# A change to a kernel

A Trainium2 kernel in Tile. Each change is traced through the code before it is run; then its result is given, and at the end why.

## The inputs

From the reference program:

~~~python
D_MODEL = 2048
BATCH = 1
SEQ = 512
DEPTH = 1
CTX_LEN = 256
GRID_W = 64
HEAD_DIM = 128
DA_HEADS = 8
DA_HALF = HEAD_DIM // 2
MLA_HEADS = 8
MLA_NOPE = 128
MLA_ROPE = 64
MLA_V = 128
Q_RANK = 384
KV_RANK = 256
ROPE_DIM = 64
ROPE_BASE = 10000.0
D_FF = 5632
CONV_W = 3
N_MOD = 6
EPS = 1e-6
Q_BLOCK = 128
DA_WIDTH = DA_HEADS * HEAD_DIM
MLA_WIDTH = MLA_HEADS * MLA_V
MIX_WIDTH = DA_WIDTH + MLA_WIDTH
MLA_QK = MLA_NOPE + MLA_ROPE
IN_WIDTH = 3 * DA_WIDTH + Q_RANK + KV_RANK + MLA_ROPE
DA_SCALE = 1.0 / math.sqrt(DA_HALF)
MLA_SCALE = 1.0 / math.sqrt(MLA_QK)
kernel_name = "hybrid_diffattn_mla_convffn_dit_layer"
_drawn_inputs = setup_inputs
def setup_inputs(seed: int = 0) -> dict:
    key = jax.random.key(seed)
    ks = jax.random.split(key, 24)
    f32 = jnp.float32
    def nrm(k, shape, fan_in, gain=1.0):
        return (gain * fan_in ** -0.5) * jax.random.normal(k, shape, f32)
    def gain(k, shape):
        return 1.0 + 0.05 * jax.random.normal(k, shape, f32)
    L = DEPTH
    return {
        "x": jax.random.normal(ks[0], (BATCH, SEQ, D_MODEL), f32),
        "c": jax.random.normal(ks[1], (BATCH, D_MODEL), f32),
        "ctx": jax.random.normal(ks[2], (BATCH, CTX_LEN, D_MODEL), f32),
        "c_ctx": jax.random.normal(ks[3], (D_MODEL,), f32),
        "w_ada": nrm(ks[4], (L, D_MODEL, N_MOD * D_MODEL), D_MODEL, 0.5),
        "b_ada": 0.02 * jax.random.normal(ks[5], (L, N_MOD * D_MODEL), f32),
        "norm1_w": gain(ks[6], (L, D_MODEL)),
        "w_in": nrm(ks[7], (L, D_MODEL, IN_WIDTH), D_MODEL),
        "q_norm_w": gain(ks[8], (L, Q_RANK)),
        "kv_norm_w": gain(ks[9], (L, KV_RANK)),
        "w_uq": nrm(ks[10], (L, Q_RANK, MLA_HEADS * MLA_QK), Q_RANK),
        "w_ukv": nrm(ks[11], (L, KV_RANK, MLA_HEADS * (MLA_NOPE + MLA_V)), KV_RANK),
        "lambda_q1": 0.1 * jax.random.normal(ks[12], (L, DA_HALF), f32),
        "lambda_k1": 0.1 * jax.random.normal(ks[13], (L, DA_HALF), f32),
        "lambda_q2": 0.1 * jax.random.normal(ks[14], (L, DA_HALF), f32),
        "lambda_k2": 0.1 * jax.random.normal(ks[15], (L, DA_HALF), f32),
        "subln_w": gain(ks[16], (L, HEAD_DIM)),
        "w_o": nrm(ks[17], (L, MIX_WIDTH, D_MODEL), MIX_WIDTH),
        "norm2_w": gain(ks[18], (L, D_MODEL)),
        "w_up": nrm(ks[19], (L, D_MODEL, 2 * D_FF), D_MODEL),
        "conv_w": nrm(ks[20], (L, CONV_W, D_FF), CONV_W),
        "conv_b": 0.02 * jax.random.normal(ks[21], (L, D_FF), f32),
        "w_down": nrm(ks[22], (L, D_FF, D_MODEL), D_FF),
        "final_w": gain(ks[23], (D_MODEL,)),
    }
def setup_inputs(seed=0):
    import zlib
    import numpy as np
    out = dict(_drawn_inputs(seed))
    spreads = {}
    factors = {'norm1_w': 8.0,
     'q_norm_w': 8.0,
     'kv_norm_w': 8.0,
     'w_uq': 3.329,
     'lambda_q1': 7.862,
     'lambda_k1': 3.184,
     'lambda_q2': 64.0,
     'lambda_k2': 7.039,
     'subln_w': 6.104,
     'norm2_w': 3.615,
     'conv_b': 8.0}
    for name, (base, spread) in spreads.items():
        noise = np.random.default_rng([zlib.crc32(name.encode()), seed]).standard_normal(out[name].shape)
        drawn = base * np.exp(spread * noise) if base else spread * noise
        out[name] = __import__('jax').numpy.asarray(drawn.astype(out[name].dtype))
    for name, factor in factors.items():
        out[name] = (out[name] * factor).astype(out[name].dtype)
    return out
~~~

## The kernel

This version passes the check below.

~~~python
import math
from contextlib import ExitStack
import concourse.bass as bass
import concourse.tile as tile
from concourse import mybir
from concourse.masks import make_identity
from concourse._compat import with_exitstack
F32 = mybir.dt.float32
F32R = mybir.dt.float32r
BF16 = mybir.dt.bfloat16
AF = mybir.ActivationFunctionType
ALU = mybir.AluOpType
AX = mybir.AxisListType
PSUM = bass.MemoryType.PSUM
P = 128
D = 2048
KT = D // P
T = 512
C = 256
TT = T + C
GRID_W = 64
NH = 8
QR, KVR = 384, 256
DFF = 5632
NFT = DFF // P
EPS = 1e-6
LAMBDA_INIT = 0.2
DA_SCALE = 1.0 / math.sqrt(64)
MLA_SCALE = 1.0 / math.sqrt(192)
NKEY = TT // P
NQT = T // P
FC = 4
NFC = NFT // FC
NPRE = 2
_SMALL = [("b_ada", 96), ("n1", 16), ("n2", 16), ("fw", 16), ("qn", 3), ("kvn", 2), ("sub", 1),
          ("cw", 3 * NFT), ("cb", NFT), ("lam", 256), ("cc", 2 * KT)]
OFF = {}
_o = 0
for _n, _w in _SMALL:
    OFF[_n] = _o
    _o += _w
NSMALL = _o
@with_exitstack
def layer_kernel(ctx: ExitStack, tc: tile.TileContext, small, rope, c_row, cc_row, x_t, ctx_t, ada, ada_k,
                 w_g0, w_f, w_v, w_uqn, w_uqr, w_ukv, w_o, w_up0, w_up, w_dn, out_t):
    nc = tc.nc
    pe, ve, sc, gp = nc.tensor, nc.vector, nc.scalar, nc.gpsimd
    cst = ctx.enter_context(tc.tile_pool(name="cst", bufs=1))
    dram = ctx.enter_context(tc.tile_pool(name="dram", bufs=1, space=bass.MemoryType.DRAM))
    ps_s = ctx.enter_context(tc.tile_pool(name="ps_s", bufs=2, space=PSUM))
    ps_b = tc.alloc_tile_pool(name="ps_b", bufs=4, space=PSUM)
    wp = ctx.enter_context(tc.tile_pool(name="wp", bufs=3))
    n = [0]
    def nm(s):
        n[0] += 1
        return f"{s}{n[0]}"
    def s_tile():
        return ps_s.tile([P, 1024], F32, tag="s", name=nm("s"))
    def b_tile(tag="b", bufs=4):
        return ps_b.tile([P, 512], F32, tag=tag, name=nm(tag), bufs=bufs)
    def split(dst_h, dst_l, src, scale=None):
        if scale is None:
            sc.copy(dst_h, src)
            ve.tensor_tensor(dst_l, src, dst_h.bitcast(F32), op=ALU.subtract)
        else:
            sc.mul(dst_h, src, scale)
            ve.scalar_tensor_tensor(out=dst_l, in0=src, scalar=scale, in1=dst_h.bitcast(F32),
                                    op0=ALU.mult, op1=ALU.subtract)
    def wblock(src, cols=1024):
        raw = wp.tile([P, 1024], F32, tag="wr", name=nm("wr"))
        nc.sync.dma_start(raw[:, :cols], src)
        hi = wp.tile([P, 1024], F32R, tag="wh", name=nm("wh"))
        lo = wp.tile([P, 1024], F32R, tag="wl", name=nm("wl"))
        split(hi[:, :cols], lo[:, :cols], raw[:, :cols])
        return hi, lo
    def split_tiles(pool, tags, shape, bufs, src, scale=None):
        hl = [pool.tile(shape, F32R, tag=g, name=nm(g), bufs=bufs) for g in tags]
        split(hl[0], hl[1], src, scale)
        return hl
    def mm3(out, st, mv, start, stop, skip=False):
        kw = {"skip_group_check": True} if skip else {}
        pe.matmul(out, st[0], mv[0], start=start, stop=False, **kw)
        pe.matmul(out, st[0], mv[1], start=False, stop=False, **kw)
        pe.matmul(out, st[1], mv[0], start=False, stop=stop, **kw)
    sm = ctx.enter_context(tc.tile_pool(name="sm", bufs=1))
    smt = cst.tile([P, NSMALL], F32, name="smt")
    nc.sync.dma_start(smt, small)
    def col(name, j=0):
        o = OFF[name] + j
        return smt[:, o:o + 1]
    ropet = cst.tile([P, 2, T], F32, name="ropet")
    ident = cst.tile([P, P], F32, name="ident")
    make_identity(nc, ident)
    ones32 = cst.tile([P, P], F32, name="ones32")
    ve.memset(ones32, 1.0)
    epst = cst.tile([P, 1], F32, name="epst")
    ve.memset(epst, EPS)
    modx = cst.tile([P, 96], F32, name="modx")
    modc = cst.tile([P, 16], F32, name="modc")
    a1 = cst.tile([P, 2 * KT], F32, name="a1")
    b1 = cst.tile([P, KT], F32, name="b1")
    a2 = cst.tile([P, KT], F32, name="a2")
    neglam = cst.tile([P, 1], F32, name="neglam")
    subs = cst.tile([P, 1], F32, name="subs")
    silu_c = dram.tile([1, D], F32, name="silu_c")
    q0_d = dram.tile([2, P, T], F32, name="q0_d")
    cq_d = [dram.tile([2, P, T], F32, name=f"cq_d{i}") for i in range(3)]
    ckv_d = [dram.tile([2, P, TT], F32, name=f"ckv_d{i}") for i in range(2)]
    o_d = [dram.tile([P, T], F32, name=f"o_d{h}") for h in range(NH)]
    kr_d = dram.tile([2, P, TT], F32, name="kr_d")
    k_d = [dram.tile([2, P, TT], F32, name=f"k_d{h}") for h in range(NH)]
    v_d = [dram.tile([4, P, 2, NKEY, P], F32, name=f"v_d{i}") for i in range(2)]
    def apply_rope(out, ps, tmp):
        t2 = tmp()
        ve.tensor_tensor(out, ps, ropet[:, 0, :], op=ALU.mult)
        ve.stream_shuffle(t2, ps, mask=[i ^ 16 for i in range(32)])
        ve.tensor_tensor(t2, t2, ropet[:, 1, :], op=ALU.mult)
        ve.tensor_tensor(out, out, t2, op=ALU.add)
    def exp_ln_tables():
        tc.keep_in_program_order(sc.preload_act_table_set("natural_log_exp_and_others"))
    def rstd(out, ssq, dim, t1, t2):
        sc.activation(out, ssq, AF.Ln, bias=epst, scale=1.0 / dim)
        sc.activation(out, out, AF.Exp, scale=-0.5)
        ve.tensor_scalar(out=t1, in0=ssq, scalar1=1.0 / dim, scalar2=EPS, op0=ALU.mult, op1=ALU.add)
        ve.scalar_tensor_tensor(out=t2, in0=out, scalar=-0.5, in1=out, op0=ALU.mult, op1=ALU.mult)
        ve.tensor_tensor(t2, t2, t1, op=ALU.mult)
        ve.scalar_tensor_tensor(out=out, in0=t2, scalar=1.5, in1=out, op0=ALU.add, op1=ALU.mult)
    def gemv(pool, j, srcs, bufs=2):
        w = pool.tile([P, D], F32, tag="ada", name=nm("ada"), bufs=bufs)
        nc.sync.dma_start(w, ada[j])
        for i, (vec, dst) in enumerate(srcs):
            junk = w if i == len(srcs) - 1 else pool.tile([P, D], BF16, tag="junk", name=nm("junk"), bufs=1)
            ve.tensor_tensor_reduce(out=junk, in0=w, in1=vec, op0=ALU.mult, op1=ALU.add, scale=1.0,
                                    scalar=col("b_ada", j), accum_out=dst[:, j:j + 1])
    ap_ = tc.alloc_tile_pool(name="ap", bufs=32, side="right")
    def a2k(dt=F32):
        return ap_.tile([P, 512], dt, tag="a2k", name=nm("a2k"))
    hcp = tc.alloc_tile_pool(name="hcp", bufs=17)
    def c2k(dt=F32):
        return hcp.tile([P, 512], dt, tag="c2k", name=nm("c2k"))
    st = tc.alloc_tile_pool(name="st", bufs=1, reuse_waits="tile")
    cb = st.tile([P, D], F32, name="cb")
    ccb = st.tile([P, D], F32, name="ccb")
    ccol = smt[:, OFF["cc"]:OFF["cc"] + 2 * KT]
    sc.activation(ccol, ccol, AF.Silu)
    ve.tensor_scalar(out=b1, in0=smt[:, OFF["b_ada"] + 16:OFF["b_ada"] + 32], scalar1=1.0, scalar2=None, op0=ALU.add)
    sqs = st.tile([P, TT], F32, name="sqs")
    g0b = [b_tile() for _ in range(4)]
    acc = g0b[3]
    xs, cs = [], []
    def load_x(kt):
        xt = a2k()
        nc.sync.dma_start(xt, x_t[kt])
        xs.append(xt)
        if kt % 2 == 0:
            ct = c2k()
            nc.sync.dma_start(ct, ctx_t[kt // 2])
            cs.append(ct)
        sq = sqs if kt == 0 else st.tile([P, TT], F32, tag="h", name=nm("sq"), bufs=2)
        sc.square(sq[:, :T], xt)
        sc.square(sq[:, T:], cs[-1][:, (kt % 2) * C:(kt % 2 + 1) * C])
        if kt:
            ve.tensor_tensor(sqs, sqs, sq, op=ALU.add)
    def modulation(g):
        for i in range(2):
            gemv(st, 2 * g + i, [(cb, modx), (ccb, modc)])
        for hf in range(2):
            wk = st.tile([P, 8, 2 * P], F32, tag="adak", name=nm("adak"), bufs=2)
            nc.sync.dma_start(wk, ada_k[g, hf])
            for j in range(8):
                kt = hf * 8 + j
                pe.matmul(acc[:2, :2 * P], ccol[:, 2 * kt:2 * kt + 2], wk[:, j], start=kt == 0, stop=kt == KT - 1)
        row = st.tile([P, TT], F32, tag="h", name=nm("row"), bufs=2)[:2, :2 * P]
        sc.copy(row, acc[:2, :2 * P])
        for i in range(2):
            kt = 2 * g + i
            o = 2 * P + 2 * i
            pe.transpose(acc[:, o:o + 2], row[:, i * P:(i + 1) * P], ident[:2, :2])
            ve.tensor_scalar(out=a1[:, 2 * kt:2 * kt + 2], in0=acc[:, o:o + 2], scalar1=b1[:, kt:kt + 1],
                             scalar2=col("n1", kt), op0=ALU.add, op1=ALU.mult)
    for kt in range(KT):
        load_x(kt)
    for row, wide in ((c_row, cb), (cc_row, ccb)):
        nc.sync.dma_start(wide[0:1], row)
        sc.activation(wide[0:1], wide[0:1], AF.Silu)
        if wide is cb:
            nc.sync.dma_start(silu_c, cb[0:1])
        for j in range(0, D, 512):
            t = b_tile()
            pe.matmul(t, ones32[0:1], wide[0:1, j:j + 512], start=True, stop=True)
            sc.copy(wide[:, j:j + 512], t)
    ssq = s_tile()
    for c0, c1 in ((0, T), (T, TT)):
        pe.matmul(ssq[:, c0:c1], ones32, sqs[:, c0:c1], start=True, stop=True)
    exp_ln_tables()
    rinv = st.tile([P, TT], F32, name="rinv")
    nt2 = st.tile([P, TT], F32, tag="h", name="nt2", bufs=2)
    with tc.high_priority():
        rstd(rinv, ssq[:, :TT], D, sqs, nt2)
    for g in range(NPRE):
        modulation(g)
    nc.sync.dma_start(ropet, rope)
    lt = cst.tile([P, 64], F32, name="lt")
    ls = cst.tile([P, 2], F32, name="ls")
    for i in range(2):
        o = OFF["lam"] + 128 * i
        ve.tensor_tensor_reduce(out=lt, in0=smt[:, o:o + 64], in1=smt[:, o + 64:o + 128], op0=ALU.mult,
                                op1=ALU.add, scale=1.0, scalar=0.0, accum_out=ls[:, i:i + 1])
    tc.keep_in_program_order(sc.activation(ls, ls, AF.Exp))
    ve.tensor_tensor(neglam, ls[:, 1:2], ls[:, 0:1], op=ALU.subtract)
    ve.tensor_scalar(out=neglam, in0=neglam, scalar1=-LAMBDA_INIT, scalar2=None, op0=ALU.add)
    ve.tensor_scalar(out=subs, in0=col("sub"), scalar1=1.0 - LAMBDA_INIT, scalar2=None, op0=ALU.mult)
    hx, hc = [], []
    g0s = [s_tile(), s_tile()]
    lat0 = [g0s[0][:, :512], g0s[0][:, 512:], g0s[1][:, :512], g0s[1][:, 512:], g0b[0]]
    ctx0 = [g0b[1][:, :C], g0b[1][:, C:], g0b[2][:, :C], g0b[2][:, C:]]
    for kt in range(KT):
        with tc.high_priority():
            xt = xs[kt]
            ve.tensor_tensor(xt, xt, rinv[:, :T], op=ALU.mult)
            h = st.tile([P, TT], F32, tag="h", name=nm("h"), bufs=2)
            sc.activation(h[:, :T], xt, AF.Identity, scale=a1[:, 2 * kt:2 * kt + 1], bias=modx[:, kt:kt + 1])
            hh, hl = a2k(F32R), a2k(F32R)
            split(hh, hl, h[:, :T])
            hx.append((hh, hl))
            ct = cs[kt // 2][:, (kt % 2) * C:(kt % 2 + 1) * C]
            if kt % 2 == 0:
                chh, chl = c2k(F32R), c2k(F32R)
            o = (kt % 2) * C
            ve.tensor_tensor(ct, ct, rinv[:, T:], op=ALU.mult)
            sc.activation(h[:, T:], ct, AF.Identity, scale=a1[:, 2 * kt + 1:2 * kt + 2], bias=modc[:, kt:kt + 1])
            split(chh[:, o:o + C], chl[:, o:o + C], h[:, T:])
            hc.append((chh[:, o:o + C], chl[:, o:o + C]))
            wh, wl = wblock(w_g0[kt], 640)
        for f in range(5):
            w = (wh[:, f * P:(f + 1) * P], wl[:, f * P:(f + 1) * P])
            mm3(lat0[f], w, hx[kt], kt == 0, kt == KT - 1)
            if f < 4:
                mm3(ctx0[f], w, hc[kt], kt == 0 and f % 2 == 0, kt == KT - 1, skip=True)
        if kt % 2 == 0 and kt // 2 + NPRE < KT // 2:
            modulation(kt // 2 + NPRE)
    st.release()
    kv = tc.alloc_tile_pool(name="kv", bufs=1, reuse_waits="tile")
    cb = kv.tile([P, D], F32, name="cb1")
    nc.sync.dma_start(cb, silu_c.to_broadcast([P, D]))
    gv = iter([64 + i for i in range(16)] + [48 + i for i in range(16)])
    def next_gemv(pool, count):
        for _ in range(count):
            j = next(gv, None)
            if j is not None:
                gemv(pool, j, [(cb, modx)])
    lo, hi = slice(0, 64), slice(64, 128)
    def rtmp():
        return kv.tile([P, T], F32, tag="rt", name=nm("rt"), bufs=2)
    def keys(dst, lat, co):
        k = rtmp()
        apply_rope(k, lat, rtmp)
        kh, kl = (kv.tile([P, TT], F32R, tag=g, name=nm(g), bufs=2) for g in ("kh", "kl"))
        split(kh[:, :T], kl[:, :T], k)
        split(kh[:, T:], kl[:, T:], co)
        put(dst, (kh, kl))
    def put(dst, hl):
        for i in range(2):
            nc.sync.dma_start(dst[i], hl[i].bitcast(F32))
    def stacked_queries(pool, q, scale, bufs=2):
        qs = [pool.tile([P, T], F32R, tag=f"qs{i}", name=nm("qs"), bufs=bufs) for i in range(2)]
        for i, (r, o) in enumerate(((lo, hi), (hi, lo))):
            sc.mul(qs[i][r], q[r], scale)
            ve.scalar_tensor_tensor(out=qs[i][o], in0=q[r], scalar=scale, in1=qs[i][r].bitcast(F32),
                                    op0=ALU.mult, op1=ALU.subtract)
        return qs
    def latent_norm(tiles, width, dim, wname, dst):
        s = s_tile()
        cuts = [(0, T)] if width == T else [(0, T), (T, width)]
        for i, t in enumerate(tiles):
            q = kv.tile([P, TT], F32, tag="nq", name=nm("nq"), bufs=1)
            sc.square(q[:, :width], t)
            for c0, c1 in cuts:
                pe.matmul(s[:, c0:c1], ones32, q[:, c0:c1], start=i == 0, stop=i == len(tiles) - 1)
        r, t1 = (kv.tile([P, TT], F32, tag=g, name=nm(g), bufs=1) for g in ("nr", "n1"))
        t2 = kv.tile([P, TT], F32, tag="nq", name=nm("n2"), bufs=1)
        rstd(r[:, :width], s[:, :width], dim, t1[:, :width], t2[:, :width])
        for i, t in enumerate(tiles):
            ve.scalar_tensor_tensor(out=t, in0=t, scalar=col(wname, i), in1=r[:, :width], op0=ALU.mult, op1=ALU.mult)
            hl = [kv.tile([P, TT], F32R, tag=g, name=nm(g), bufs=2)[:, :width] for g in ("kh", "kl")]
            split(hl[0], hl[1], t)
            put(dst[i], hl)
    ckv = []
    for i in range(2):
        t = kv.tile([P, TT], F32, tag="lt", name=nm("ckv"), bufs=3)
        sc.copy(t[:, :T], lat0[i])
        sc.copy(t[:, T:], ctx0[i])
        ckv.append(t)
    keys(k_d[0], lat0[2], ctx0[2])
    keys(k_d[1], lat0[3], ctx0[3])
    q = rtmp()
    apply_rope(q, lat0[4], rtmp)
    put(q0_d, stacked_queries(kv, q, DA_SCALE, 1))
    def feature(f, lat, ctxo):
        for hf in range(2):
            wh, wl = wblock(w_f[f, hf])
            for j in range(8):
                kt = hf * 8 + j
                w = (wh[:, j * P:(j + 1) * P], wl[:, j * P:(j + 1) * P])
                mm3(lat, w, hx[kt], kt == 0, kt == KT - 1)
                if ctxo is not None:
                    mm3(ctxo, w, hc[kt], kt == 0, kt == KT - 1)
    latent_norm(ckv, TT, KVR, "kvn", ckv_d)
    for f in range(7):
        lat, co = b_tile(), s_tile()
        feature(f, lat, co[:, :C])
        keys(k_d[f + 2] if f < 6 else kr_d, lat, co[:, :C])
        next_gemv(kv, 3)
    cq = []
    for i in range(3):
        lat = b_tile()
        feature(14 + i, lat, None)
        t = kv.tile([P, TT], F32, tag="lt", name=nm("cq"), bufs=3)[:, :T]
        sc.copy(t, lat)
        cq.append(t)
        next_gemv(kv, 2)
    latent_norm(cq, T, QR, "qn", cq_d)
    for half in range(2):
        s0, s1, b0, b1_ = s_tile(), s_tile(), b_tile(), b_tile()
        vo = [s0[:, :512], s0[:, 512:], s1[:, :512], s1[:, 512:], b0, b1_]
        for kb in range(8):
            wh, wl = wblock(w_v[half, kb])
            for j in range(2):
                kt = kb * 2 + j
                w = (wh[:, j * 512:(j + 1) * 512], wl[:, j * 512:(j + 1) * 512])
                for t in range(NKEY):
                    src, o = (hx[kt], t * P) if t < 4 else (hc[kt], (t - 4) * P)
                    mm3(vo[t], (src[0][:, o:o + P], src[1][:, o:o + P]), w, kt == 0, kt == KT - 1)
            next_gemv(kv, 1)
        for t in range(NKEY):
            for i, g in enumerate(split_tiles(kv, ("kh", "kl"), [P, 4, P], 2, vo[t].rearrange("p (h d) -> p h d", h=4))):
                nc.sync.dma_start(v_d[half][:, :, i, t].rearrange("h p d -> p h d"), g.bitcast(F32))
    kv.release()
    hcp.release()
    ps_b.release()
    ps_b = tc.alloc_tile_pool(name="ps_a", bufs=1, space=PSUM)
    def scores_softmax(mms, pool, tag, bufs, l):
        s = s_tile()
        for c0, c1 in ((0, T), (T, TT)):
            for i, (a, b) in enumerate(mms):
                pe.matmul(s[:, c0:c1], a, b[:, c0:c1], start=i == 0, stop=i == len(mms) - 1)
        m = sm.tile([P, 1], F32, tag="m", name=nm("m"), bufs=4)
        ve.tensor_reduce(out=m, in_=s[:, :TT], axis=AX.X, op=ALU.max, negate=True)
        p = pool.tile([P, TT], F32, tag=tag, name=nm(tag), bufs=bufs)
        sc.activation(p, s[:, :TT], AF.Exp, bias=m, accum_out=l)
        return p
    def weighted_values(pool, ws, v, dst, last=False):
        po = b_tile("po", 1)
        for kt in range(NKEY):
            pt = b_tile("f", 2) if last and kt % 3 else b_tile("pt", 1)
            for qt in range(NQT):
                pe.transpose(pt[:, qt * P:(qt + 1) * P], ws[qt][:, kt * P:(kt + 1) * P], ident)
            wth, wtl = split_tiles(pool, ("wth", "wtl"), [P, T], 2, pt)
            mm3(po, v(kt), (wth, wtl), kt == 0, kt == NKEY - 1)
        sc.copy(dst, po)
    da = tc.alloc_tile_pool(name="da", bufs=1, reuse_waits="tile")
    def da_rtmp():
        return da.tile([P, T], F32, tag="rt", name=nm("rt"), bufs=2)
    def da_queries(h):
        if h == 0:
            qs = [da.tile([P, T], F32R, tag=f"qs{i}", name=nm("qs"), bufs=2) for i in range(2)]
            for i in range(2):
                nc.sync.dma_start(qs[i].bitcast(F32), q0_d[i])
            return qs
        lat = b_tile("f", 2)
        feature(6 + h, lat, None)
        q = da_rtmp()
        apply_rope(q, lat, da_rtmp)
        return stacked_queries(da, q, DA_SCALE)
    def da_head(h, qs):
        ks = da.tile([P, 2, TT], F32R, tag="ks", name=nm("ks"), bufs=2)
        kl = da.tile([P, TT], F32R, tag="kl", name=nm("kl"), bufs=2)
        for r in (lo, hi):
            nc.sync.dma_start(ks[r].bitcast(F32), k_d[h][0].rearrange("(i p) n -> p i n", i=2))
        nc.sync.dma_start(kl.bitcast(F32), k_d[h][1])
        v = da.tile([P, 2, NKEY, P], F32R, tag="v", name=nm("v"), bufs=2)
        nc.sync.dma_start(v.bitcast(F32), v_d[h // 4][h % 4])
        ws = []
        for qt in range(NQT):
            c = slice(qt * P, (qt + 1) * P)
            l = sm.tile([P, 2], F32, tag="l", name=nm("l"), bufs=4)
            ps = [scores_softmax([(qs[i][:, c], ks[:, i]), (qs[i][r, c], kl[r])], da, f"p{i}", (8, 3)[i], l[:, i:i + 1])
                  for i, r in enumerate((lo, hi))]
            rl = sm.tile([P, 2], F32, tag="rl", name=nm("rl"), bufs=4)
            ve.reciprocal(rl, l)
            gp.tensor_scalar(out=ps[1], in0=ps[1], scalar1=rl[:, 1:2], scalar2=neglam, op0=ALU.mult, op1=ALU.mult)
            ve.scalar_tensor_tensor(out=ps[0], in0=ps[0], scalar=rl[:, 0:1], in1=ps[1], op0=ALU.mult, op1=ALU.add)
            ws.append(ps[0])
        o = da.tile([P, T], F32, tag="o", name=nm("o"), bufs=2)
        weighted_values(da, ws, lambda kt: (v[:, 0, kt], v[:, 1, kt]), o)
        nc.sync.dma_start(o_d[h], o)
    for h in range(NH):
        da_head(h, da_queries(h))
    da.release()
    ap_.release()
    bp = ctx.enter_context(tc.tile_pool(name="bp", bufs=16))
    def b2k(dt=F32):
        return bp.tile([P, 512], dt, tag="b2k", name=nm("b2k"))
    oraw = [None] * 16
    mc = tc.alloc_tile_pool(name="mc", bufs=1, side="right", reuse_waits="tile")
    def latents(src, width):
        hl = [mc.tile([P, width], F32R, name=nm("cn")) for _ in range(2)]
        for i in range(2):
            nc.sync.dma_start(hl[i].bitcast(F32), src[i])
        return hl
    cqn = [latents(d, T) for d in cq_d]
    ckvn = [latents(d, TT) for d in ckv_d]
    krh, krl = latents(kr_d, TT)
    ml = tc.alloc_tile_pool(name="ml", bufs=1, side="right", reuse_waits="tile")
    def latent_pair(pr):
        wh, wl = wblock(w_uqr[pr], 384)
        po = b_tile("f", 2)
        for j in range(3):
            mm3(po, (wh[:, j * P:(j + 1) * P], wl[:, j * P:(j + 1) * P]), cqn[j], j == 0, j == 2)
        qr = ml.tile([P, T], F32, tag="qr", name=nm("qr"), bufs=1)
        apply_rope(qr, po, lambda: ml.tile([P, T], F32, tag="rt", name=nm("rt"), bufs=2))
        qs = stacked_queries(ml, qr, MLA_SCALE)
        qn, kn, vs = [], [], []
        qw = wblock(w_uqn[pr], 768)
        kw = wblock(w_ukv[pr])
        def queries_keys(i):
            po = b_tile("f", 2)
            for j in range(3):
                o = i * 384 + j * P
                mm3(po, [w[:, o:o + P] for w in qw], cqn[j], j == 0, j == 2)
            qn.append(split_tiles(ml, ("qnh", "qnl"), [P, T], 2, po, MLA_SCALE))
            t = [ml.tile([P, TT], F32R, tag=g, name=nm(g), bufs=2) for g in ("knh", "knl")]
            for c0, c1 in ((0, T), (T, TT)):
                po = b_tile("f", 2)[:, :c1 - c0]
                for j in range(2):
                    o = i * 256 + j * P
                    mm3(po, [w[:, o:o + P] for w in kw], [c[:, c0:c1] for c in ckvn[j]], j == 0, j == 1)
                split(t[0][:, c0:c1], t[1][:, c0:c1], po)
            kn.append(t)
        queries_keys(0)
        for t in range(NKEY):
            po = b_tile("f", 2)[:, :256]
            for j in range(2):
                o = 512 + j * 256
                mm3(po, [c[:, t * P:(t + 1) * P] for c in ckvn[j]], [w[:, o:o + 256] for w in kw], j == 0, j == 1)
            vs.append(split_tiles(ml, ("mvh", "mvl"), [P, 256], 12, po))
        queries_keys(1)
        return qs, qn, kn, vs
    def sub_norm(h):
        q, rs, t1, t2 = (ml.tile([P, T], F32, tag=g, name=nm(g), bufs=1) for g in ("sq", "sr", "s1", "s2"))
        oraw[h] = b2k()
        nc.sync.dma_start(oraw[h], o_d[h])
        sc.square(q, oraw[h])
        po = b_tile("f", 2)
        pe.matmul(po, ones32, q, start=True, stop=True)
        rstd(rs, po, P, t1, t2)
        ve.scalar_tensor_tensor(out=oraw[h], in0=oraw[h], scalar=subs, in1=rs, op0=ALU.mult, op1=ALU.mult)
    nxt = latent_pair(0)
    for h in range(NH):
        i = h % 2
        if i == 0:
            qs, qn, kn, vs = nxt
        r = slice(64 * i, 64 * i + 64)
        ws = []
        for qt in range(NQT):
            c = slice(qt * P, (qt + 1) * P)
            l = sm.tile([P, 1], F32, tag="ml", name=nm("ml"), bufs=4)
            p = scores_softmax([(qn[i][0][:, c], kn[i][0]), (qn[i][0][:, c], kn[i][1]), (qn[i][1][:, c], kn[i][0]),
                                (qs[i][:, c], krh), (qs[i][r, c], krl[r])], ml, "w", 8, l)
            ve.reciprocal(l, l)
            ve.tensor_scalar(out=p, in0=p, scalar1=l, scalar2=None, op0=ALU.mult)
            ws.append(p)
        if i == 0 and h + 2 < NH:
            nxt = latent_pair(h // 2 + 1)
        sub_norm(h)
        oraw[8 + h] = b2k()
        weighted_values(ml, ws, lambda kt: [v[:, i * P:(i + 1) * P] for v in vs[kt]], oraw[8 + h], h == NH - 1)
    ml.release()
    mc.release()
    ps_b.release()
    ps_b = ctx.enter_context(tc.tile_pool(name="ps_c", bufs=4, space=PSUM))
    ap_ = tc.alloc_tile_pool(name="ap2", bufs=32, side="right", reuse_waits="tile")
    wo = tc.alloc_tile_pool(name="wo", bufs=1, reuse_waits="tile")
    cb = wo.tile([P, D], F32, name="cb2")
    nc.sync.dma_start(cb, silu_c.to_broadcast([P, D]))
    osp = []
    for h in range(16):
        hl = a2k(F32R), a2k(F32R)
        split(hl[0], hl[1], oraw[h])
        osp.append(hl)
    def add_square(pool, ss, x, first):
        if first:
            sc.square(ss, x)
        else:
            q = pool.tile([P, T], F32, tag="sq", name=nm("sq"), bufs=2)[:, :x.shape[1]]
            sc.square(q, x)
            gp.tensor_tensor(out=ss, in0=ss, in1=q, op=ALU.add)
    def token_norm(pool, ss, last):
        n = ss.shape[1]
        po = b_tile()[:, :n]
        pe.matmul(po, ones32, ss, start=True, stop=False)
        for i, x in enumerate(last):
            q = pool.tile([P, T], F32, tag="sq", name=nm("sq"), bufs=2)[:, :n]
            sc.square(q, x)
            pe.matmul(po, ones32, q, start=False, stop=i == len(last) - 1)
        r, t1, t2 = (pool.tile([P, T], F32, tag=g, name=nm(g), bufs=1)[:, :n] for g in ("nr", "n1", "n2"))
        rstd(r, po, D, t1, t2)
        return r
    x1, ss = [], wo.tile([P, T], F32, name="ss")
    gv = iter([32 + i for i in range(16)])
    for g in range(4):
        if g % 2:
            outs = [b_tile() for _ in range(4)]
        else:
            s0, s1 = s_tile(), s_tile()
            outs = [s0[:, :512], s0[:, 512:], s1[:, :512], s1[:, 512:]]
        for kb in range(8):
            next_gemv(wo, 2)
            wh, wl = wblock(w_o[g, kb])
            order = [(j, i) for j in range(2) for i in range(4)]
            for j, i in sorted(order, key=lambda t: t[1]) if kb == 7 else order:
                kt, o = kb * 2 + j, j * 512 + i * P
                mm3(outs[i], (wh[:, o:o + P], wl[:, o:o + P]), osp[kt], kt == 0, kt == 15)
        for i in range(4):
            dt = g * 4 + i
            xr = wo.tile([P, T], F32, tag="xr", name=nm("xr"), bufs=3)
            nc.sync.dma_start(xr, x_t[dt])
            x = b2k()
            ve.scalar_tensor_tensor(out=x, in0=outs[i], scalar=modx[:, 32 + dt:33 + dt], in1=xr,
                                    op0=ALU.mult, op1=ALU.add)
            x1.append(x)
            if g < 3:
                add_square(wo, ss, x, dt == 0)
    for dt in range(KT):
        ve.scalar_tensor_tensor(out=a2[:, dt:dt + 1], in0=modx[:, 64 + dt:65 + dt], scalar=1.0,
                                in1=col("n2", dt), op0=ALU.add, op1=ALU.mult)
    r = token_norm(wo, ss, x1[12:])
    hx = []
    for dt in range(KT):
        t = wo.tile([P, T], F32, tag="xr", name=nm("xn"), bufs=3)
        ve.tensor_tensor(t, x1[dt], r, op=ALU.mult)
        h = wo.tile([P, T], F32, tag="h", name=nm("h"), bufs=2)
        sc.activation(h, t, AF.Identity, scale=a2[:, dt:dt + 1], bias=modx[:, 48 + dt:49 + dt])
        hl = a2k(F32R), a2k(F32R)
        split(hl[0], hl[1], h)
        hx.append(hl)
    wo.release()
    ff = tc.alloc_tile_pool(name="ff", bufs=1, reuse_waits="tile")
    cb = ff.tile([P, D], F32, name="cb3")
    nc.sync.dma_start(cb, silu_c.to_broadcast([P, D]))
    def first_pair():
        ss_ = [s_tile(), s_tile()]
        for kb in range(8):
            wh, wl = wblock(w_up0[kb])
            for j in range(2):
                kt = kb * 2 + j
                for i in range(4):
                    o = j * 512 + i * P
                    mm3(ss_[i // 2][:, (i % 2) * 512:(i % 2 + 1) * 512], (wh[:, o:o + P], wl[:, o:o + P]), hx[kt],
                        kt == 0, kt == KT - 1)
        return [activate(ft, s) for ft, s in enumerate(ss_)]
    def up(ft):
        s = s_tile()
        for i in range(2):
            o = s[:, i * 512:(i + 1) * 512]
            for hf in range(2):
                wh, wl = wblock(w_up[ft - 2, i, hf])
                for j in range(8):
                    kt = hf * 8 + j
                    mm3(o, (wh[:, j * P:(j + 1) * P], wl[:, j * P:(j + 1) * P]), hx[kt], kt == 0, kt == KT - 1)
        return activate(ft, s)
    def activate(ft, s):
        g, u = s[:, :512], s[:, 512:]
        t = ff.tile([P, T], F32, tag="t", name=nm("t"), bufs=2)
        sc.activation(t, g, AF.Identity, scale=col("cw", NFT + ft), bias=col("cb", ft))
        ve.scalar_tensor_tensor(out=t[:, 1:], in0=g[:, :T - 1], scalar=col("cw", ft), in1=t[:, 1:],
                                op0=ALU.mult, op1=ALU.add)
        ve.scalar_tensor_tensor(out=t[:, :T - 1], in0=g[:, 1:], scalar=col("cw", 2 * NFT + ft), in1=t[:, :T - 1],
                                op0=ALU.mult, op1=ALU.add)
        sc.activation(t, t, AF.Silu)
        a = ff.tile([P, T], F32, tag="sq", name=nm("a"), bufs=2)
        ve.tensor_tensor(a, t, u, op=ALU.mult)
        hl = [ff.tile([P, T], F32R, tag=g_, name=nm(g_), bufs=6) for g_ in ("ah", "al")]
        split(hl[0], hl[1], a)
        return hl
    def down(c, acts, ts=slice(0, T), then=None):
        for dp in range(8):
            wh, wl = wblock(w_dn[c, dp])
            for i in range(2):
                dt = dp * 2 + i
                po = b_tile()[:, :ts.stop - ts.start]
                for f in range(FC):
                    o = f * 256 + i * P
                    mm3(po, (wh[:, o:o + P], wl[:, o:o + P]), [a[:, ts] for a in acts[f]], f == 0, f == FC - 1)
                ve.scalar_tensor_tensor(out=x1[dt][:, ts], in0=po, scalar=modx[:, 80 + dt:81 + dt],
                                        in1=x1[dt][:, ts], op0=ALU.mult, op1=ALU.add)
                if then:
                    then(dt)
    for i in range(16):
        gemv(ff, 80 + i, [(cb, modx)])
    acts = first_pair() + [up(ft) for ft in range(2, FC)]
    for c in range(1, NFC):
        nxt = [up(c * FC + f) for f in range(FC)]
        down(c - 1, acts)
        acts = nxt
    norms = []
    for th in range(2):
        ts = slice(th * 256, (th + 1) * 256)
        ss = ff.tile([P, 256], F32, tag="ss", name=nm("ss"), bufs=2)
        down(NFC - 1, acts, ts, lambda dt: add_square(ff, ss, x1[dt][:, ts], dt == 0) if dt < 12 else None)
        norms.append(ss)
    exp_ln_tables()
    for th in range(2):
        ts = slice(th * 256, (th + 1) * 256)
        r = token_norm(ff, norms[th], [x[:, ts] for x in x1[12:]])
        for dt in range(KT):
            y = a2k()[:, :256]
            ve.scalar_tensor_tensor(out=y, in0=x1[dt][:, ts], scalar=col("fw", dt), in1=r, op0=ALU.mult, op1=ALU.mult)
            nc.sync.dma_start(out_t[dt][:, ts], y)
    ff.release()
    ap_.release()
def _rope_tables(np):
    rows = T // GRID_W
    inv = np.float32(10000.0) ** (-np.arange(16, dtype=np.float32) / np.float32(16))
    row = np.repeat(np.arange(rows), GRID_W).astype(np.float32)
    colp = np.tile(np.arange(GRID_W), rows).astype(np.float32)
    out = np.zeros((P, 2, T), np.float32)
    for p in range(P):
        ang = (row if p % 64 < 32 else colp) * inv[p % 16]
        out[p, 0] = np.cos(ang)
        out[p, 1] = np.sin(ang) * (-1 if p % 32 < 16 else 1)
    return out
def _layout(np, i):
    c = np.ascontiguousarray
    cols = lambda v: v.reshape(-1, P).T
    small = [cols(i["b_ada"][0]), cols(i["norm1_w"][0]), cols(i["norm2_w"][0]), cols(i["final_w"]),
             cols(i["q_norm_w"][0]), cols(i["kv_norm_w"][0]), cols(i["subln_w"][0]),
             np.concatenate([cols(i["conv_w"][0][j]) for j in range(3)], 1), cols(i["conv_b"][0])]
    lam = np.concatenate([i[f"lambda_{n}"][0] for n in ("q1", "k1", "q2", "k2")])
    small.append(np.broadcast_to(lam, (P, 256)))
    small.append(np.stack([cols(i["c"][0]), cols(i["c_ctx"])], 2).reshape(P, 2 * KT))
    w_in = i["w_in"][0]
    q, k, v = (w_in[:, j * 1024:(j + 1) * 1024] for j in range(3))
    cqw, ckvw, krw = w_in[:, 3072:3456], w_in[:, 3456:3712], w_in[:, 3712:]
    g0 = np.concatenate([ckvw, k[:, :256], q[:, :128]], 1)
    feats = np.concatenate([k[:, 256:], krw, krw, q[:, 128:], cqw], 1)
    def stationary(w):
        n = w.shape[1] // P
        return c(w.reshape(2, 8, P, n, P).transpose(3, 0, 2, 1, 4).reshape(n, 2, P, 1024))
    uq = i["w_uq"][0].reshape(3, P, NH, 192)
    uqn = uq[..., :128].reshape(3, P, 4, 2, P).transpose(2, 1, 3, 0, 4).reshape(4, P, 768)
    uqr = uq[..., 128:].reshape(3, P, 4, 128).transpose(2, 1, 0, 3).reshape(4, P, 384)
    ukv = i["w_ukv"][0].reshape(2, P, NH, 256)
    ukn = ukv[..., :128].reshape(2, P, 4, 2, P).transpose(2, 1, 3, 0, 4).reshape(4, P, 512)
    uv = ukv[..., 128:].reshape(2, P, 4, 256).transpose(2, 1, 0, 3).reshape(4, P, 512)
    w_up = i["w_up"][0].reshape(2, 8, P, 2, NFT, P)
    w_up0 = w_up[..., :2, :].reshape(8, 2, P, 2, 2, P).transpose(0, 2, 1, 4, 3, 5).reshape(8, P, 1024)
    w_up = w_up[..., 2:, :].transpose(4, 3, 0, 2, 1, 5).reshape(NFT - 2, 2, 2, P, 1024)
    w_dn = i["w_down"][0].reshape(NFC, FC, P, 8, 256).transpose(0, 3, 2, 1, 4).reshape(NFC, 8, P, 1024)
    return {
        "small": c(np.concatenate(small, 1)),
        "rope": _rope_tables(np),
        "c_row": c(i["c"].reshape(1, D)),
        "cc_row": c(i["c_ctx"].reshape(1, D)),
        "x_t": c(i["x"][0].T).reshape(KT, P, T),
        "ctx_t": c(i["ctx"][0].T.reshape(8, 2, P, C).transpose(0, 2, 1, 3)).reshape(8, P, 2 * C),
        "ada": c(i["w_ada"][0].T).reshape(96, P, D),
        "ada_k": c(i["w_ada"][0][:, D:2 * D].reshape(2, 8, P, 8, 2 * P).transpose(3, 0, 2, 1, 4)),
        "w_g0": c(g0.reshape(KT, P, 640)),
        "w_f": stationary(feats),
        "w_v": c(v.reshape(8, 2, P, 2, 512).transpose(3, 0, 2, 1, 4)).reshape(2, 8, P, 1024),
        "w_uqn": c(uqn), "w_uqr": c(uqr), "w_ukv": c(np.concatenate([ukn, uv], 2)),
        "w_o": c(i["w_o"][0].reshape(8, 2, P, 4, 512).transpose(3, 0, 2, 1, 4)).reshape(4, 8, P, 1024),
        "w_up0": c(w_up0), "w_up": c(w_up), "w_dn": c(w_dn),
    }
def kernel(**inputs):
    import numpy as np
    import concourse.bacc as bacc
    from concourse.bass_utils import run_bass_kernel_spmd
    arrays = _layout(np, {k: np.asarray(v) for k, v in inputs.items()})
    nc = bacc.Bacc("TRN2", target_bir_lowering=False, num_devices=1)
    args = {k: nc.dram_tensor(f"in_{k}", a.shape, mybir.dt.from_np(a.dtype), kind="ExternalInput").ap()
            for k, a in arrays.items()}
    out = nc.dram_tensor("out_t", (KT, P, T), F32, kind="ExternalOutput").ap()
    with tile.TileContext(nc) as tc:
        layer_kernel(tc, out_t=out, **args)
    r = run_bass_kernel_spmd(nc, [{f"in_{k}": a for k, a in arrays.items()}], core_ids=[0])
    y = r.results[0]["out_t"]
    return np.ascontiguousarray(y.reshape(D, T).T).reshape(1, T, D)
~~~

## The check

Each version is built for the chip and then run in the instruction-level simulator with its race detector on. The run must end, and the outputs must be finite and agree with the reference within bounds. A version can fail by a data race, a semaphore race, a deadlock, NaN or inf, wrong values, a read of memory that it has not written, or a refusal by the build. The simulator fills memory that was never written with NaN and refuses most reads of bytes that still belong to an earlier tile. Tile gives a tile its slot at its first write; tiles of one tag take their slots in the order in which the code first writes them, while other ready work may be reordered; a deadlock over slots is found when the kernel is built.

## Change 1, to the kernel above

~~~diff
--- before.py
+++ after.py
@@ -180,6 +180,43 @@
                              scalar2=col("n1", kt), op0=ALU.add, op1=ALU.mult)
     for kt in range(KT):
         load_x(kt)
+    ve.tensor_scalar(out=b1, in0=smt[:, OFF["b_ada"] + 16:OFF["b_ada"] + 32], scalar1=1.0, scalar2=None, op0=ALU.add)
+    sqs = st.tile([P, TT], F32, name="sqs")
+    g0b = [b_tile() for _ in range(4)]
+    acc = g0b[3]
+    xs, cs = [], []
+    def load_x(kt):
+        xt = a2k()
+        nc.sync.dma_start(xt, x_t[kt])
+        xs.append(xt)
+        if kt % 2 == 0:
+            ct = c2k()
+            nc.sync.dma_start(ct, ctx_t[kt // 2])
+            cs.append(ct)
+        sq = sqs if kt == 0 else st.tile([P, TT], F32, tag="h", name=nm("sq"), bufs=2)
+        sc.square(sq[:, :T], xt)
+        sc.square(sq[:, T:], cs[-1][:, (kt % 2) * C:(kt % 2 + 1) * C])
+        if kt:
+            ve.tensor_tensor(sqs, sqs, sq, op=ALU.add)
+    def modulation(g):
+        for i in range(2):
+            gemv(st, 2 * g + i, [(cb, modx), (ccb, modc)])
+        for hf in range(2):
+            wk = st.tile([P, 8, 2 * P], F32, tag="adak", name=nm("adak"), bufs=2)
+            nc.sync.dma_start(wk, ada_k[g, hf])
+            for j in range(8):
+                kt = hf * 8 + j
+                pe.matmul(acc[:2, :2 * P], ccol[:, 2 * kt:2 * kt + 2], wk[:, j], start=kt == 0, stop=kt == KT - 1)
+        row = st.tile([P, TT], F32, tag="h", name=nm("row"), bufs=2)[:2, :2 * P]
+        sc.copy(row, acc[:2, :2 * P])
+        for i in range(2):
+            kt = 2 * g + i
+            o = 2 * P + 2 * i
+            pe.transpose(acc[:, o:o + 2], row[:, i * P:(i + 1) * P], ident[:2, :2])
+            ve.tensor_scalar(out=a1[:, 2 * kt:2 * kt + 2], in0=acc[:, o:o + 2], scalar1=b1[:, kt:kt + 1],
+                             scalar2=col("n1", kt), op0=ALU.add, op1=ALU.mult)
+    for kt in range(KT):
+        load_x(kt)
     for row, wide in ((c_row, cb), (cc_row, ccb)):
         nc.sync.dma_start(wide[0:1], row)
         sc.activation(wide[0:1], wide[0:1], AF.Silu)
@@ -215,22 +252,19 @@
     lat0 = [g0s[0][:, :512], g0s[0][:, 512:], g0s[1][:, :512], g0s[1][:, 512:], g0b[0]]
     ctx0 = [g0b[1][:, :C], g0b[1][:, C:], g0b[2][:, :C], g0b[2][:, C:]]
     for kt in range(KT):
+        ct = cs[kt // 2][:, (kt % 2) * C:(kt % 2 + 1) * C]
+        if kt % 2 == 0:
+            chh, chl = c2k(F32R), c2k(F32R)
+        o = (kt % 2) * C
+        hx.append((a2k(F32R), a2k(F32R)))
+        hc.append((chh[:, o:o + C], chl[:, o:o + C]))
         with tc.high_priority():
-            xt = xs[kt]
-            ve.tensor_tensor(xt, xt, rinv[:, :T], op=ALU.mult)
-            h = st.tile([P, TT], F32, tag="h", name=nm("h"), bufs=2)
-            sc.activation(h[:, :T], xt, AF.Identity, scale=a1[:, 2 * kt:2 * kt + 1], bias=modx[:, kt:kt + 1])
-            hh, hl = a2k(F32R), a2k(F32R)
-            split(hh, hl, h[:, :T])
-            hx.append((hh, hl))
-            ct = cs[kt // 2][:, (kt % 2) * C:(kt % 2 + 1) * C]
-            if kt % 2 == 0:
-                chh, chl = c2k(F32R), c2k(F32R)
-            o = (kt % 2) * C
-            ve.tensor_tensor(ct, ct, rinv[:, T:], op=ALU.mult)
-            sc.activation(h[:, T:], ct, AF.Identity, scale=a1[:, 2 * kt + 1:2 * kt + 2], bias=modc[:, kt:kt + 1])
-            split(chh[:, o:o + C], chl[:, o:o + C], h[:, T:])
-            hc.append((chh[:, o:o + C], chl[:, o:o + C]))
+            for i, (x, r, m, (hh, hl)) in enumerate(((xs[kt], rinv[:, :T], modx, hx[kt]), (ct, rinv[:, T:], modc, hc[kt]))):
+                b = m[:, kt:kt + 1]
+                ve.scalar_tensor_tensor(out=x, in0=x, scalar=a1[:, 2 * kt + i:2 * kt + i + 1], in1=r,
+                                        op0=ALU.mult, op1=ALU.mult)
+                sc.activation(hh, x, AF.Identity, bias=b)
+                ve.scalar_tensor_tensor(out=hl, in0=x, scalar=b, in1=hh.bitcast(F32), op0=ALU.add, op1=ALU.subtract)
             wh, wl = wblock(w_g0[kt], 640)
         for f in range(5):
             w = (wh[:, f * P:(f + 1) * P], wl[:, f * P:(f + 1) * P])
~~~

### Trace

1. The diff, in order.
 - Hunk 1 repeats, after the first `load_x` loop, the block from `b1` to the loop. It touches `b1`, tag `sqs` in `st` (bufs 1), four more `b` tiles in `ps_b`, fresh `xs`/`cs` lists, both function definitions, and 16 more `a2k` and 8 more `c2k` loads.
 - Hunk 2 moves the `a2k`/`c2k` `tile()` calls for `hx` and `hc` to the top of the trip.
 - Hunk 2 also drops the `h` staging tile and `split`. `xs[kt]` and `ct` are scaled in place, `hh` is written by `sc.activation`, and `hl` by a vector op that reads `x`, `b` and `hh`.

2. Who writes the names used after the repetition? `b1` gets the same value again from `smt`, which the DMA wrote. The second `sqs` is first written by `sc.square(sq[:, :T], xt)` at kt=0, then the other half, then fifteen adds; it covers all 768 columns before `pe.matmul(ssq...)` reads it. The result is one sum of squares, not a doubled one, because a new tile is started. Closed for values.

3. Can the second `sqs` get its single slot? The first `sqs` is accessed only by the first loop's squares and adds, and no later line holds it, since `sqs` is rebound before `ssq` and `rstd`. Its release depends on work already able to finish. The name `"sqs"` appears twice; nothing printed says whether a repeated name matters.

4. PSUM: four old `g0b` tiles plus four new ones against bufs=4? `acc = g0b[3]` is rebound before any call of `modulation`, so the old four are never written and, with slots given at first write, take none. The broadcast matmuls' `t = b_tile()` tiles are written next and copied out at once, and the new `g0b` are written later. Here first-write order departs from the order of the tile() calls, but so it did before, and slots follow first writes. `s` and `b` together occupy 4 + 4 banks, unchanged.

5. Slots of `c2k`, bufs=17. The first eight `cs` tiles end with their squares, and the second eight live on. The pairs `chh`, `chl` are first written at even kt. At kt=0: 8 + 2 = 10 live. At kt=8: `cs[4..7]` is 4, earlier pairs 8, new pair 2, so 14. At kt=14: `cs[7]` is 1, earlier pairs 14, new pair 2, so 17. At kt=15 no new tile appears. It fits exactly, with `cs[7]` still live while `chl` is written.

6. Slots of `a2k`, bufs=32, in the loading phase. The first 16 `xs` tiles are read by `sc.square(sq[:, :T], xt)` only, so they free. The second 16 bring the peak to at most 32, and the following first writes can reuse the first 16. No block arises here.

7. Slots of `a2k` in the rewritten loop. Question: how many are live when `hl` of a trip is first written? The deciding line is `ve.scalar_tensor_tensor(out=hl, in0=x, scalar=b, in1=hh.bitcast(F32), ...)`: `x` is `xs[kt]`, still being read by the very instruction that first writes `hl`.
 - kt=0: 16 `xs`, `hh`, `hl`: 18.
 - kt=8: `xs[8..15]` is 8, earlier pairs 16, new pair 2: 26.
 - kt=14: `xs[14]` and `xs[15]`, pairs 28, new pair 2: 32, just full.
 - kt=15: `xs[15]`, pairs 30, new pair 2: 33, against 32.

8. Did the old loop also need 33 at kt=15? There, `sc.activation(h[:, :T], xt, ...)` was the last reader of `xt`, and `split(hh, hl, h[:, :T])` read `h` and `hh`, not `xt`. `xs[15]` was released before `hl` was written, so the count was 30 + 2 = 32. The constant 32 fitted that form exactly. With `h` gone, the count disagrees by one tile.

9. Can some other tile give up a slot? The pairs `hx[0..14]` are read by `feature` for f = 0..6, by the cq features, by the `w_v` loop and by `feature(6 + h, lat, None)` in the head loop. Each of those accumulation groups runs through `kt` 0..15 and so needs `hx[15][1]`. A chain of reused PSUM slots separates the last of them from here: `lat` in tag `f` cannot be filled for h=7 before earlier heads' queries are consumed, which need their kt=15 matmuls. The release of any pair therefore waits, through these groups, on `hl` of kt=15. `xs[15]` waits on that same `hl` instruction. The 16 tiles of the first loading pass are already gone and were counted as free. No spare slot exists.

10. Does moving the `tile()` calls, or `tc.high_priority()`, alter this? Slots come at first write, so the move changes nothing. Within a tag the first writes stay in code order: `hh`, then `hl`, per kt. Priority only reorders ready work; the write of `hl` at kt=15 is not ready. Nor does the in-place first op take a new slot, as `x` already has one.

11. Remaining places, briefly. Arithmetic: x·a1·rinv in place, then Identity plus bias gives `hh`, and (x + b) − hh gives `hl`, the same modulation. Column `2 * kt + i` picks latent for i=0 and context for i=1, matching `modx` and `modc`. The vector ops take two SBUF tensors with `[P, 1]` scalars, all starting at partition 0, so the Trainium skill's warning on VectorE inputs in different quadrants does not apply. `hh` is fully written before it is read. `r` and `m` are rebound later before use. SBUF growth is nil, since repeated tags share their slots.

12. Weighing. Values, operands, PSUM and `c2k` all close. The `a2k` pool needs a 33rd slot at kt=15: the instruction that would first write `hl` must finish before the tile whose slot it needs can be released. That is a self-wait on every schedule, which the slot allocation should meet while the kernel is built, ahead of any simulation result. The forecast is a deadlock over slots.

Verdict before the run: it deadlocks (chance of passing: 4 in 100).

### Result

The version deadlocked.

~~~text
DeadlockException: Deadlock detected!
Tile a2k246_1333 (needed by I-1336, InstTensorScalarPtr from kernel.py::267) is waiting for a slot of tag 'a2k' of pool 'ap' (bufs=32); all of that tag's slots are held by a2k114_487, a2k115_488, a2k126_564, a2k127_565, a2k133_607, a2k134_608, a2k145_684, a2k146_685, a2k152_727, a2k153_728, a2k164_804, a2k165_805, a2k171_847, a2k172_848, a2k183_924, a2k184_925, a2k190_967, a2k191_968, a2k202_1044, a2k203_1045, a2k209_1087, a2k210_1088, a2k221_1164, a2k222_1165, a2k228_1207, a2k229_1208, a2k233_1248, a2k234_1249, a2k240_1291, a2k241_1292, a2k245_1332, a2k85_355.
Tile wh292_1596 (needed by I-1598, InstTensorCopy from kernel.py::63) is waiting for a slot of tag 'wh' of pool 'wp' (bufs=3); all of that tag's slots are held by wh248_1342, wh277_1463, wh280_1517.
Tile wr309_1781 (needed by I-1782, InstDMACopy from kernel.py::71) is waiting for a slot of tag 'wr' of pool 'wp' (bufs=3); all of that tag's slots are held by wr291_1594, wr294_1648, wr306_1727.
If the tiles on a line above must be live at the same time, raise bufs= for their tag or give some of them another tag.
  line 719, in kernel: with tile.TileContext(nc) as tc:
~~~

## Trying a fix

Step 7 found this fault: at kt=15, `a2k246_1333` is `hl`, needed by I-1336. The 32 `a2k` slots hold 30 earlier pair tiles, `a2k245_1332` as `hh`, and `a2k85_355` as `xs[15]`, which I-1336 itself reads. The `wh` and `wr` waits are likely downstream.

~~~diff
--- before.py
+++ after.py
@@ -260,10 +260,12 @@
         hc.append((chh[:, o:o + C], chl[:, o:o + C]))
         with tc.high_priority():
+            h = st.tile([P, TT], F32, tag="h", name=nm("h"), bufs=2)
             for i, (x, r, m, (hh, hl)) in enumerate(((xs[kt], rinv[:, :T], modx, hx[kt]), (ct, rinv[:, T:], modc, hc[kt]))):
                 b = m[:, kt:kt + 1]
-                ve.scalar_tensor_tensor(out=x, in0=x, scalar=a1[:, 2 * kt + i:2 * kt + i + 1], in1=r,
+                y = (h[:, :T], h[:, T:])[i]
+                ve.scalar_tensor_tensor(out=y, in0=x, scalar=a1[:, 2 * kt + i:2 * kt + i + 1], in1=r,
                                         op0=ALU.mult, op1=ALU.mult)
-                sc.activation(hh, x, AF.Identity, bias=b)
-                ve.scalar_tensor_tensor(out=hl, in0=x, scalar=b, in1=hh.bitcast(F32), op0=ALU.add, op1=ALU.subtract)
+                sc.activation(hh, y, AF.Identity, bias=b)
+                ve.scalar_tensor_tensor(out=hl, in0=y, scalar=b, in1=hh.bitcast(F32), op0=ALU.add, op1=ALU.subtract)
             wh, wl = wblock(w_g0[kt], 640)
         for f in range(5):
~~~

The last reader of `xs[15]` is now the scaling into `h`, ahead of both pair writes, so `a2k` needs 30 + 2 = 32 slots. Tag `h` already has two slots of this shape, so SBUF does not grow, and its order against `row` is that of the passing kernel. `c2k` still peaks at 17. The fused three-operation modulation stays. The remaining risk is a fault hidden behind the deadlock, such as the repeated block or rounding; both look sound. Chance of passing: 90 in 100.

The patched version passed the check.

The pass bears out the cause: with the scaled product in `h`, `a2k` fits its 32 slots. The patched version was not run on a chip. The patch cures the fault and keeps the fused modulation, but gives up the in-place product and the dropped staging tile. The context half was staged too, which no run tested alone; by the count of step 5 it fitted its 17 slots in place.

## Why change 1 failed

The deciding rule is how Tile gives out slots: a tile takes its slot at its first write, and a slot comes free only after the last access of the tile that holds it. An instruction cannot wait for a slot held by its own input. Before the change, the activation into `h` was the last reader of `xt`, so `xs[15]` could be released before `hl` was first written.

On a chip. The build stops while the instructions are being ordered, so no program exists and nothing reaches a chip.

The trace in hindsight. The forecast was right, by the true cause. Step 7 decided it, step 8 gives the reason the old form fitted, and step 9 excludes any other release; all three hold.

Step 3 left open whether the repeated name `sqs` matters. The patched version keeps the repetition, so it does not fail this check. The same pass supports steps 4 and 5: the patch leaves the PSUM tiles alone, and staging the context product does not change the peak of 17 in `c2k`.

To carry over. When a change drops a staging tile and works in place on a tile sharing its tag with the outputs, count the tag's live tiles at each output's first write on the trip where most of them are live (here the last), including any input that same instruction still reads, and compare the count with `bufs`.
